# A change to a kernel

A Trainium2 kernel in raw Bass. Each change is traced through the code before it is run; then its result is given, and at the end why.

## The inputs

From the reference program:

~~~python
D_MODEL = 1024
BATCH = 1
SEQ = 256
DEPTH = 2
N_EVEN = (DEPTH + 1) // 2
N_ODD = DEPTH // 2
DIFF_HEADS = 4
DIFF_QK_DIM = 64
DIFF_V_DIM = 2 * DIFF_QK_DIM
ATTN_Q_BLOCK = 128
MOBA_HEADS = 4
MOBA_HEAD_DIM = 128
MOBA_BLOCK = 256
MOBA_TOPK = 3
MOBA_Q_CHUNK = 64
DIFF_QK_W = DIFF_HEADS * 2 * DIFF_QK_DIM
DIFF_V_W = DIFF_HEADS * DIFF_V_DIM
MOBA_W = MOBA_HEADS * MOBA_HEAD_DIM
HY_IN_W = 2 * DIFF_QK_W + DIFF_V_W + 3 * MOBA_W
HY_MIX_W = DIFF_V_W + MOBA_W
GLA_HEADS = 4
GLA_K_W = D_MODEL // 2
GLA_V_W = D_MODEL
GLA_DK = GLA_K_W // GLA_HEADS
GLA_DV = GLA_V_W // GLA_HEADS
GLA_GATE_RANK = 16
GLA_GATE_NORM = 16.0
GLA_CHUNK = 64
GLA_IN_W = 2 * GLA_K_W + 2 * GLA_V_W + GLA_GATE_RANK
D_FF = 4 * D_MODEL
ROPE_THETA = 10000.0
LN_EPS = 1e-5
RMS_EPS = 1e-5
DEEPNORM_ALPHA = (2 * DEPTH) ** 0.25
DEEPNORM_BETA = (8 * DEPTH) ** -0.25
N_MIXERS = 2
N_ATTN_LAYERS = (DEPTH + 1) // 2
N_POOL_LAYERS = DEPTH // 2
GRID_W = 64
EPS = 1e-6
HEAD_DIM = 64
N_KV_HEADS = 4
def setup_inputs(seed=0):
    out = dict(first_inputs(seed))
    for name, value in second_inputs(seed + 1).items():
        if name != "x":
            out[name + "_2"] = value
    return out
def setup_inputs(seed=0):
    import zlib
    import numpy as np
    out = dict(_drawn_inputs(seed))
    spreads = {}
    factors = {'diff_subln': 8.0,
     'gla_b_gate': 8.0,
     'gla_norm': 8.0,
     'attn_norm_2': 3.687,
     'attn_q_gain_2': 8.0,
     'attn_k_gain_2': 7.687,
     'xattn_norm_2': 7.551,
     'mem_norm_2': 5.282,
     'ffn_conv_b_2': 2.941}
    for name, (base, spread) in spreads.items():
        noise = np.random.default_rng([zlib.crc32(name.encode()), seed]).standard_normal(out[name].shape)
        drawn = base * np.exp(spread * noise) if base else spread * noise
        out[name] = jnp.asarray(drawn.astype(out[name].dtype))
    for name, factor in factors.items():
        out[name] = (out[name] * factor).astype(out[name].dtype)
    return out
~~~

## The kernel

This version passes the check below. Parts that the changes do not touch are left out, as marked.

~~~python
from contextlib import ExitStack
import numpy as np
import concourse.bass as bass
from concourse import mybir
from concourse.alu_op_type import AluOpType as ALU
ACT = mybir.ActivationFunctionType
AX = mybir.AxisListType.X
F32 = mybir.dt.float32
F32R = mybir.dt.float32r
BF16 = mybir.dt.bfloat16
U8 = mybir.dt.uint8
P = 128
D = 1024
T = 256
TT = T // P
KT = D // P
# ... lines 17 to 57 left out
class Stage:
    slabs = frees = readies = 0
    def __init__(self, n, evacs, readies=0, prep=4):
        self.s0, self.f0, self.r0 = Stage.slabs, Stage.frees, Stage.readies
# ... lines 62 to 66 left out
FILL_BANK = (7, 4, 5, 7, 4, 6, 6, 7, 7, 7)
def plan():
    Stage.slabs = Stage.frees = Stage.readies = 0
    st = {}
    def fill(gap):
        st["fill" + gap] = Stage(FILL_GAPS.count(gap), 0, 0, 0)
    st["hy_in"] = Stage(12, 12, 6)
    st["hy_out"] = Stage(4, 0, 2)
    fill("A")
    st["ffn0"] = Stage(2 * SQ_GROUPS, SQ_GROUPS)
    fill("B")
    st["gla"] = Stage(13, 5 + 8, 4)
    fill("C")
    st["gla_out"] = Stage(4, 0, 2)
    fill("D")
    st["ffn1"] = Stage(2 * SQ_GROUPS, SQ_GROUPS)
    fill("E")
    st["qkv"] = Stage(6, 6, 3)
    fill("F")
    st["wo"] = Stage(4, 0, 2)
    fill("G")
    for i in range(2):
        if i:
            st["kv1"] = Stage(6, 2 + 2, 2, 0)
        st[f"xq{i}"] = Stage(4, 4)
        st[f"xo{i}"] = Stage(4, 0, 2)
        if i == 0:
            fill("H")
# ... lines 95 to 99 left out
NORMS = ["mem", "hy_heads", "ln_mix0", "ln_ffn0", "gla_heads", "ln_mix1", "ln_ffn1", "attn", "qk_k", "qk_q0", "qk_q1",
         "xattn0", "ffn0", "pool", "xattn1", "ffn1", "final"]
PREPS = ["hy_in", "hy_out", "ffn0", "gla", "gla_out", "ffn1", "qkv", "wo", "xq0", "xo0", "conv0", "xq1", "xo1", "conv1"]
XNS = ["hy_heads", "gla_heads", "attn", "xattn0", "ffn0", "pool", "xattn1", "ffn1", "final"]
# ... lines 104 to 116 left out
def build(nc, d):
    st, S = plan()
    out = d["out"]
    with ExitStack() as ctx:
# ... lines 121 to 127 left out
        xhl = sb("xhl", [P, KT, 2, T], F32R)
        mT = sb("mT", [P, KT, 2, T], F32R)
        X = sb("X", [P, TT, D])
        xn = sb("xn", [P, TT, D])
# ... lines 132 to 177 left out
        xflat = xn[:, :, :].rearrange("p t d -> p (t d)")
# ... lines 179 to 184 left out
        kd = xn[:, 0, :].rearrange("p (t n) -> p t n", t=TT)
        maskbf, identbf = bfc[:, 0:P], bfc[:, P:2 * P]
        lam_in = ar(HY_PT, 4, 64)
        xk = ar(XA_K, KT, T)
# ... lines 189 to 210 left out
        bank_free = sem("bank_free")
# ... lines 212 to 235 left out
        xn_ready = sem("xn_ready")
# ... lines 237 to 241 left out
        blk_dve = sem("blk_dve")
# ... lines 243 to 298 left out
        pmix_done = sem("pmix_done")
# ... lines 300 to 309 left out
        QK_PAIRS = [("gqa", t, j) for t in range(TT) for j in range(4)]
        XA_PAIRS = [("x", t, j) for j in range(2) for t in range(TT)]
        Q_HY, Q_QK = 0, len(HY_PAIRS)
        Q_XA = [Q_QK + len(QK_PAIRS), Q_QK + len(QK_PAIRS) + len(XA_PAIRS)]
        SCALE = {"diff": 64 ** -0.5, "moba": 128 ** -0.5, "gqa": 64 ** -0.5, "x": 256 ** -0.5}
        HY_FILLS = [(None, 0), (None, 2), ("diff", 0), ("diff", 2)] + [(None, b) for b in (8, 10, 12, 14)]
        QK_FILLS = [(None, b) for b in (8, 10, 0, 2, 4, 6)]
        def cols(kind, j):
            return {"diff": 2 * j, "moba": 8 + 2 * j, "gqa": 4 * j, "x": 2 * j}[kind]
        def key_pairs(kind, j):
            if j < 2:
                return qk[:, 4 + 2 * j:6 + 2 * j, :]
            return xn[:, 1, :].rearrange("p (b t) -> p b t", t=T)[:, 2 * (j - 2):2 * (j - 2) + 2, :]
# ... lines 323 to 344 left out
        def _(sp):
# ... lines 346 to 358 left out
            sp.wait_ge(xn_ready, xn_count("final", 0))
            sp.dma_start(out[0, 0:P, :], xn[:, 0, :]).then_inc(out_done, 16)
            for c in range(2):
                cs = slice(c * CH, (c + 1) * CH)
                sp.wait_ge(out_half, c + 1)
                sp.dma_start(out[0, P:T, cs], xn[:, 1, cs]).then_inc(out_done, 16)
            sp.wait_ge(out_done, 16 * 3)
        @block.gpsimd
        def _(pool):
# ... lines 368 to 432 left out
            for lv in range(1, len(LEVELS) + 2):
                s = (LEVELS + [P])[lv - 1]
                b2, e2 = two(ar(GL_B, 4, T), s), two(gE[:, lv % 2], s)
                mid = b2[:, :, 0, s - 1:s].to_broadcast([P, 4 * T // (2 * s), s])
                if lv >= 3:
                    pool.wait_ge(zlev_ready, lv - 2)
                ins = nc.gpsimd.tensor_tensor(e2[:, :, 0, :], mid, b2[:, :, 0, :], ALU.subtract)
                if s < P:
                    ins = nc.gpsimd.tensor_tensor(e2[:, :, 1, :], b2[:, :, 1, :], mid, ALU.subtract)
                ins.then_inc(d_ready, 1)
            norm("gla_heads", 4, 1.0 / 256, EPS_RMS1)
            pool.wait_ge(xn_ready, xn_count("gla_heads"))
# ... lines 445 to 469 left out
            norm("xattn0", 1, 1.0 / D, EPS_RMS2)
            pool.wait_ge(xn_ready, xn_count("xattn0"))
# ... lines 472 to 474 left out
            pool.wait_ge(xn_ready, xn_count("ffn0"))
# ... lines 476 to 480 left out
            pool.wait_ge(xn_ready, xn_count("pool"))
# ... lines 482 to 485 left out
            pool.wait_ge(xn_ready, xn_count("xattn1"))
# ... lines 487 to 498 left out
        def _(act):
# ... lines 500 to 511 left out
            def prep(name, base=0, ts=range(TT)):
                for t in ts:
                    for half in range(2):
                        act.wait_ge(tr_done, 4 * PREPS.index(name) + 2 * t + half + 1)
                        nc.scalar.activation(xh[:, 4 * half:4 * half + 4, t * P:(t + 1) * P], bank4(tr_bank(t, half, base, name)), ACT.Copy)\
                            .then_inc(xh_done, 1)
# ... lines 518 to 523 left out
            def copy_low(stage, j, dst, bank, scale=1.0):
                act.wait_ge(slab_used, stage.s0 + j + 1)
                nc.scalar.activation(dst, halves(bank)[1], ACT.Copy, scale=scale).then_inc(q_low, 1)
# ... lines 527 to 532 left out
            def rms_stats(src, w, v, ts=range(TT), junk=xn):
# ... lines 534 to 541 left out
            def fill_out(gap, k=0):
                i = FILL_GAPS.index(gap) + k
                l, kind, j = FILLS[i]
                act.wait_ge(slab_used, st["fill" + gap].s0 + k + 1)
# ... lines 546 to 548 left out
                nc.scalar.activation(dst, bank2(FILL_BANK[i]), ACT.Copy).then_inc(fill_done, 1)
# ... lines 550 to 559 left out
            def blocks(base, fills, bank=4, fs=None):
                for f in fs or range(0, len(fills), 2):
                    kind, n = fills[f]
                    act.wait_ge(blk_T, base + f + 1)
                    if kind:
                        for a in range(2):
                            kp = key_pairs(kind, n + a)
                            for u in range(2):
                                hs = slice(64 * u, 64 * u + 64)
                                ins = nc.scalar.activation(kp[hs, u, :], bank2(bank + f % 4)[hs, a, :], ACT.Copy)
                    else:
                        ins = nc.scalar.activation(qk[:, n:n + 2, :], bank2(bank + f % 4), ACT.Copy)
                    ins.then_inc(blk_act, 1)
# ... lines 573 to 625 left out
            def conv(name, l, base, cbase):
# ... lines 627 to 630 left out
                def mid(part, dst, ft, e, i):
                    act.wait_ge(bank_free, at(i, 8, stage.f0 + 4 + e + 1))
# ... lines 633 to 637 left out
                def group(g, i=None):
# ... lines 639 to 643 left out
                    mid(0, cg[:, g % 2], 2 * g, 2 * g, i)
# ... lines 645 to 651 left out
                    mid(1, cv[:, g % 2], FT2 + 2 * g, 2 * g + 1, i)
# ... lines 653 to 700 left out
            blocks(0, HY_FILLS, fs=(0, 2))
            splits(g, 10, 12)
            blocks(0, HY_FILLS, fs=(4, 6))
# ... lines 704 to 758 left out
            for t in range(TT):
                rv = ar(A_NAT, TT, 2048)[:, t, D:2 * D]
                act.wait_ge(bank_free, g.f0 + 4 + 5 + 8)
# ... lines 762 to 765 left out
            for t in range(TT):
                act.wait_ge(go_ready, t + 1)
                for hp in range(2):
                    ins = nc.scalar.activation(xn[:, t, hp * CH:(hp + 1) * CH], ps[t + 2 * hp][:, :], ACT.Square)
# ... lines 770 to 784 left out
            def keys(j):
                copy_b(st["kv1"], j, xk[:, 4 + 2 * j:6 + 2 * j, :])
# ... lines 787 to 806 left out
            for c, (h0, nh) in enumerate(QK_HEADS):
                splits(g, 2 * c, 2 * c + 2)
                copy_a(g, (c, 2 * c), lambda t: nat[:, t, QKV_COLS[c]:QKV_COLS[c] + CH], base=4)
                for t in range(TT):
                    e = 2 * c + t
                    act.wait_ge(bank_free, g.f0 + 4 + e + 1)
                    if e >= 2:
                        act.wait_ge(var_ready, norm_count("qk_k", 0) + e - 2)
                    nc.scalar.activation(ar(QK_SQ, 2, CH)[:, e % 2, 0:64 * nh], nat[:, t, 64 * h0:64 * (h0 + nh)], ACT.Square).then_inc(sq_done, 1)
                if c == 1:
                    blocks(8, QK_FILLS, 0, (0,))
            blocks(8, QK_FILLS, 0, (2,))
            splits(st["fillF"], 0, 1)
            def exps_q(k):
                _, t, j = QK_PAIRS[k]
                q = Q_QK + k
                act.wait_ge(nb_ready, q + 1)
                if k >= 2:
                    act.wait_ge(pT_ready, q - 1)
                sc = score_bank("gqa", k % 2, T)
                for u in range(4):
                    h = 4 * j + u
                    ins = nc.scalar.activation(ar(QK_P, 2, 4, T)[:, k % 2, u, :], sc[:, u // 2, u % 2, :], ACT.Exp, bias=nb[:, t, h:h + 1],
                                               scale=qsc[:, t, 0, h:h + 1], accum_out=rs[:, t, h:h + 1])
                ins.then_inc(exp_done, 1)
            for k in range(len(QK_PAIRS)):
                exps_q(k)
# ... lines 834 to 841 stand in the diff
            splits(st["wo"], 0, 1)
            prep("wo", ts=(1,))
            mem_prep(1)
            splits(st["wo"], 1, 2)
            rms_stats(X, x_ready, x_at("wo"), (0,))
            splits(st["wo"], 2, 3)
            rms_stats(X, x_ready, x_at("wo"), (1,))
            for l in range(2):
                if l == 0:
                    splits(st["wo"], 3, 4)
                    splits(st["fillG"], 0, 1)
                    prep("xq0")
                    fill_out("G")
                g = st[f"xq{l}"]
                def queries(j):
                    copy_low(g, j, qk[:, 2 * j:2 * j + 2, :], 2 * j, SCALE["x"])
                def exps_x(k):
                    _, t, j = XA_PAIRS[k]
                    q = Q_XA[l] + k
# ... lines 861 to 896 left out
                if l == 0:
                    g = st["kv1"]
                    rms_stats(X, x_ready, x_at("conv0"))
                    for j in range(2):
                        splits(g, j, j + 1)
                        keys(j)
                    for b in range(4):
                        act.wait_ge(pmix_ready, b + 1)
                        nc.scalar.activation(mix[:, 2 * b:2 * b + 2, :], bank2(4 + b), ACT.Copy).then_inc(pmix_done, 1)
# ... lines 906 to 916 left out
            nc.scalar.activation(xn[:, 1, 0:CH], X[:, 1, 0:CH], ACT.Square, scale=D ** -0.5, accum_out=var[:, 1, 0:1])
            act.wait_ge(x_ready, x_count("conv1"))
            nc.scalar.activation(xn[:, 1, CH:D], X[:, 1, CH:D], ACT.Square, scale=D ** -0.5, accum_out=var[:, 1, 1:2]).then_inc(var_ready, 1)
        @block.vector
        def _(dve):
# ... lines 922 to 936 left out
            def prep(name, base=0, ts=range(TT)):
                for t in ts:
                    for half in range(2):
                        dve.wait_ge(xh_done, 4 * PREPS.index(name) + 2 * t + half + 1)
                        part = slice(4 * half, 4 * half + 4), slice(t * P, (t + 1) * P)
                        nc.vector.tensor_tensor(xl[:, part[0], part[1]], bank4(tr_bank(t, half, base, name)), xh[:, part[0], part[1]].bitcast(F32),
                                                ALU.subtract).then_inc(bank_free, 1)
            def add_low(k, dst, bank, scale=1.0):
                dve.wait_ge(q_low, k + 1)
                nc.vector.scalar_tensor_tensor(dst, halves(bank)[0], scale, dst, ALU.mult, ALU.add).then_inc(bank_free, 1)
# ... lines 947 to 994 left out
            def ln_ffn(l, f):
                w = wait_ffn(st[f"ffn{l}"].s0 + 2 * SQ_GROUPS, f)
                gg, bb = gain(f"ln_ffn_g{l}"), gain(f"ln_ffn_b{l}")
                for t in range(TT):
# ... lines 999 to 1007 left out
                    step(nc.vector.scalar_tensor_tensor(xn[:, t, :], X[:, t, :], nmean[:, t:t + 1], gg, ALU.add, ALU.mult))
                    sync()
                    dve.wait_ge(rstd_ready, norm_count(f"ln_ffn{l}", t))
                    nc.vector.scalar_tensor_tensor(X[:, t, :], xn[:, t, :], rstd[:, t, 0:1], bb, ALU.mult, ALU.add).then_inc(x_ready, 1)
# ... lines 1012 to 1050 left out
            def rms_apply(name, gain_name, src=X, dst=xn, done=xn_ready, ts=range(TT)):
# ... lines 1052 to 1055 left out
            def blocks(base, fills, bank=4, fs=None):
                for f in fs or range(1, len(fills), 2):
                    kind, n = fills[f]
                    dve.wait_ge(blk_T, base + f + 1)
                    if kind:
                        for a in range(2):
                            kp = key_pairs(kind, n + a)
                            for u in range(2):
                                hs = slice(64 * u, 64 * u + 64)
                                ins = nc.vector.tensor_copy(kp[hs, u, :], bank2(bank + f % 4)[hs, a, :])
                    else:
                        ins = nc.vector.tensor_copy(qk[:, n:n + 2, :], bank2(bank + f % 4))
                    ins.then_inc(blk_dve, 1)
# ... lines 1069 to 1117 left out
            def ffn(name, base, lbase):
# ... lines 1119 to 1121 left out
                def group(g, i=None):
# ... lines 1123 to 1125 left out
                    dve.wait_ge(bank_free, at(i, TURN // 2, stage.f0 + 4 + g + 1))
# ... lines 1127 to 1260 left out
            dve.wait_ge(bank_free, g.f0 + 4 + 4)
            for t in range(TT):
                rope(nat[:, t, 0:1024], xn[:, 0, :], 16, 32, rope_d[0][:, t, :], rope_d[1][:, t, :]).then_inc(rope_done, 1)
# ... lines 1264 to 1266 left out
            dve.wait_ge(bank_free, g.f0 + 4 + 8)
            for t in range(TT):
                rope(nat[:, t, 1024:2048], xn[:, 0, :], 8, 64, rope_m[0][:, t, :], rope_m[1][:, t, :]).then_inc(rope_done, 1)
# ... lines 1270 to 1273 left out
            blocks(0, HY_FILLS, fs=(1, 3))
            splits(g, 10, 11)
            blocks(0, HY_FILLS, fs=(5, 7))
# ... lines 1277 to 1280 left out
            def moba_out(t):
# ... lines 1282 to 1284 left out
                return heads_out(xn[:, t, CH:D], ps[out_bank("moba", t, 0)][:, :], 8, 4, P, t)
# ... lines 1286 to 1289 left out
            def diff_out(t):
                dve.wait_ge(rstd_ready, norm_count("hy_heads", t))
                dst = xn[:, t, 0:CH].rearrange("p (h w) -> p h w", w=P)
                step(nc.vector.tensor_tensor(dst, bank4(out_bank("diff", t, 0)), rstd[:, t, 0:4].unsqueeze(2).to_broadcast([P, 4, P]), ALU.mult))
                sync()
                nc.vector.tensor_tensor(dst, dst, subln[:, :].unsqueeze(1).to_broadcast([P, 4, P]), ALU.mult).then_inc(xn_ready, 1)
# ... lines 1296 to 1330 left out
            dve.wait_ge(bank_free, g.f0 + 9)
# ... lines 1332 to 1359 left out
            def gla_sums(t):
                dve.wait_ge(sq_done, TT + t + 1)
                nc.vector.tensor_reduce(var[:, t, 0:4], xn[:, t, :].rearrange("p (h w) -> p h w", w=T), AX, ALU.add).then_inc(var_ready, 1)
            gla_sums(0)
            for t in range(TT):
                dve.wait_ge(rstd_ready, norm_count("gla_heads", t))
                for hp in range(2):
                    step(nc.vector.tensor_tensor(xn[:, t, hp * CH:(hp + 1) * CH].rearrange("p (h w) -> p h w", w=T), bank2(t + 2 * hp),
# ... lines 1368 to 1370 left out
                nc.vector.tensor_tensor(xn[:, t, :], xn[:, t, :], ar(A_NAT, TT, 2048)[:, t, D:2 * D], ALU.mult).then_inc(xn_ready, 1)
# ... lines 1372 to 1434 left out
            for c in (1, 2):
# ... lines 1436 to 1439 left out
                for t in range(TT):
                    dve.wait_ge(bank_free, g.f0 + 4 + 2 * c + t + 1)
# ... lines 1442 to 1444 left out
                if c == 1:
                    blocks(8, QK_FILLS, 0, (1,))
                else:
                    query_scales("qk_q0", 0)
                for t in range(TT):
                    head_sums(c, t)
            blocks(8, QK_FILLS, 0, (3,))
            def most_q(k):
                _, t, j = QK_PAIRS[k]
                dve.wait_ge(scores_ready, Q_QK + k + 1)
                most = mx[:, t, 4 * j:4 * j + 4]
                step(nc.vector.tensor_reduce(most.rearrange("p (j u) -> p j u", u=2), score_bank("gqa", k % 2, T), AX, ALU.max))
                sync()
                nc.vector.tensor_tensor(nb[:, t, 4 * j:4 * j + 4], most, qsc[:, t, 1, 4 * j:4 * j + 4], ALU.mult).then_inc(nb_ready, 1)
            def turn_q(k):
                _, t, j = QK_PAIRS[k]
                dve.wait_ge(exp_done, Q_QK + k + 1)
                nc.vector.reciprocal(rr[:, t, 4 * j:4 * j + 4], rs[:, t, 4 * j:4 * j + 4]).then_inc(q_sums, 1)
            def copy_q(k):
                dve.wait_ge(pT_ready, Q_QK + k + 1)
                if k >= 2:
# ... lines 1466 to 1476 stand in the diff
            for k in range(3, len(QK_PAIRS)):
                most_q(k)
                turn_q(k - 1)
                copy_q(k - 2)
                if k == 6:
                    prep("wo", ts=(0,))
            splits(st["fillF"], 1, 2)
            turn_q(7)
            copy_q(6)
            copy_q(7)
            splits(st["wo"], 0, 1)
            mem_apply(1)
            prep("wo", ts=(1,))
            mem_prep(1)
            residual_rms(st["wo"], "xattn0", "xattn_norm0")
            for l in range(2):
                if l == 0:
                    prep("xq0")
# ... lines 1495 to 1498 left out
                def most_x(k):
                    _, t, j = XA_PAIRS[k]
                    dve.wait_ge(scores_ready, Q_XA[l] + k + 1)
                    nc.vector.tensor_reduce(nb[:, t, 2 * j:2 * j + 2], bank2(k % 2), AX, ALU.max, negate=True).then_inc(nb_ready, 1)
                def turn_x(k):
                    _, t, j = XA_PAIRS[k]
                    dve.wait_ge(exp_done, Q_XA[l] + k + 1)
                    nc.vector.reciprocal(rr[:, t, 2 * j:2 * j + 2], rs[:, t, 2 * j:2 * j + 2]).then_inc(x_sums, 1)
                def copy_x(k):
                    dve.wait_ge(pT_ready, Q_XA[l] + k + 1)
# ... lines 1509 to 1515 left out
                for j in range(3):
                    splits(st[f"xq{l}"], j, j + 1)
# ... lines 1518 to 1521 left out
                splits(st[f"xq{l}"], 3, 4)
# ... lines 1523 to 1567 left out
                if l == 0:
# ... lines 1569 to 1572 left out
                    for t in range(TT):
                        for c in range(2):
                            cs = slice(c * CH, (c + 1) * CH)
                            dve.wait_ge(py_ready, 2 * t + c + 1)
                            step(nc.vector.tensor_tensor(xn[:, t, cs], ps[2 * t + c][:, :], gs[:, cs], ALU.mult))
                            sync()
                            ins = nc.vector.tensor_tensor(X[:, t, cs], X[:, t, cs], xn[:, t, cs], ALU.add)
# ... lines 1580 to 1588 left out
            for c in range(2):
                cs = slice(c * CH, (c + 1) * CH)
                nc.vector.scalar_tensor_tensor(xn[:, 1, cs], X[:, 1, cs], rstd[:, 1, 0:1], gg[:, cs], ALU.mult, ALU.mult).then_inc(out_half, 1)
        @block.tensor
        def _(pe):
            def slab(s, i=None, step=0):
                pe.wait_ge(wl_ready, at(i, step, s + 1))
            def prep(src, w, v, base=0, warm=0, ts=range(TT), pairs=None):
                for t in ts:
                    if t and warm:
                        stay_warm(warm, 4)
                    pe.wait_ge(w, v(t))
                    for half in range(2):
                        for k in range(4):
                            c = (4 * half + k) * P
                            ins = nc.tensor.transpose(ps[tr_bank(t, half, base, pairs)][:, k * P:(k + 1) * P], src[:, t, c:c + P], ident)
                        ins.then_inc(tr_done, 1)
            def stay_warm(n, bank):
                for _ in range(n):
                    nc.tensor.matmul(ps[bank][:, :], zero_bf[:, 0:P], zero_bf[:, :], start=True, stop=True)
            def chunk_a(stage, c, j, free=None, base=0, between=None, x=(xh, xl)):
                for half in range(2):
# ... lines 1611 to 1616 left out
                    for t, ks in ((0, (0, 1)), (1, (0, 1)), (0, (2, 3)), (1, (2, 3))) if s < 2 else [(t, range(4)) for t in range(TT)]:
                        if s < 2 and (t, ks[0]) == (0, 2):
                            slab(s)
                        if half == 0:
                            pe.wait_ge(bank_free, (stage.f0 if free is None else free) + 2 * c + t + 1)
                        if free is None and c == 0:
                            pe.wait_ge(bank_free, stage.f0 + (4 if half else 2 * t + 1))
                        o = ps[base + 2 * (c % 2) + t][:, :]
                        ts = slice(t * P, (t + 1) * P)
                        for k in ks:
# ... lines 1627 to 1629 left out
                            ins = nc.tensor.matmul(o, x[1][:, kt, ts], wa[:, k, :], start=False, stop=(kt == KT - 1))
# ... lines 1631 to 1635 left out
            def project_heads(stage, in_first, in_last=None):
                for t in range(TT):
                    ts = slice(t * P, (t + 1) * P)
                    for half in range(2):
                        for c in range(2):
# ... lines 1641 to 1646 left out
                            for k in range(4):
                                kt = 4 * half + k
                                if t == 0 and c == 0 and k % 2 == 0:
                                    pe.wait_ge(bank_free, stage.f0 + kt // 2 + 1)
                                nc.tensor.matmul(o, xh[:, kt, ts], wa[:, k, :], start=(kt == 0), stop=False)
                                nc.tensor.matmul(o, xh[:, kt, ts], wb[:, k, :], start=False, stop=False)
                                ins = nc.tensor.matmul(o, xl[:, kt, ts], wa[:, k, :], start=False, stop=(kt == KT - 1))
# ... lines 1654 to 1659 left out
            def project_out(stage, src, w, v, between=None, first=True):
                if first:
                    prep(src, w, v, ts=(0,))
                for t in range(TT):
                    ts = slice(t * P, (t + 1) * P)
                    for c in range(2):
                        for half in range(2):
# ... lines 1667 to 1672 left out
                            if c == 0:
                                pe.wait_ge(bank_free, stage.f0 + 2 * t + half + 1)
                            wa, wb = pair(s, CH)
                            o = ps[2 * c + t][:, :]
                            for k in range(4):
                                kt = 4 * half + k
                                nc.tensor.matmul(o, xh[:, kt, ts], wa[:, k, :], start=(kt == 0), stop=False)
                                nc.tensor.matmul(o, xh[:, kt, ts], wb[:, k, :], start=False, stop=False)
                                ins = nc.tensor.matmul(o, xl[:, kt, ts], wa[:, k, :], start=False, stop=(kt == KT - 1))
                            if t == 1:
                                ins.then_inc(slab_used, 1)
                        if t == 0:
                            ins.then_inc(bank_ready, 1)
            def mem_prep(l):
                pe.wait_ge(mem_normed, 2 * l + 2)
                for t in range(TT):
                    for half in range(2):
                        for k in range(4):
# ... lines 1691 to 1697 stand in the diff
                    if a and mid:
# ... lines 1699 to 1715 stand in the diff
                for t in range(TT):
                    if t and mid:
# ... lines 1718 to 1723 stand in the diff
                ins.then_inc(slab_used, 1)
            def slab_up(s, bank, tiles=(0, 1), i=None, step=0, stage=None):
                slab(s, i, step)
                wa, wb = pair(s, T)
                if stage:
                    pe.wait_ge(bank_free, stage.f0 + 2)
                for a in tiles:
                    o = bank2(bank)[:, a, :]
                    cs = slice(a * P, (a + 1) * P)
                    for kt in range(KT):
                        if stage and a == tiles[0] and kt % 4 == 0:
                            pe.wait_ge(xh_done, 4 * stage.prep + 3 + kt // 4)
                        nc.tensor.matmul(o, wa[:, kt, cs], xh[:, kt, :], start=(kt == 0), stop=False)
                        nc.tensor.matmul(o, wb[:, kt, cs], xh[:, kt, :], start=False, stop=False)
                    for kt in range(KT):
                        if stage and a == tiles[0] and kt % 4 == 0:
                            pe.wait_ge(bank_free, stage.f0 + 3 + kt // 4)
                        ins = nc.tensor.matmul(o, wa[:, kt, cs], xl[:, kt, :], start=False, stop=(kt == KT - 1))
                ins.then_inc(slab_used, 1)
            def slab_wide(s, bank, i=None, step=0, stage=None):
                slab(s, i, step)
                wa, wb = pair(s, T)
                if stage:
                    pe.wait_ge(bank_free, stage.f0 + 2)
                for a in range(2):
                    if stage and a:
                        pe.wait_ge(bank_free, stage.f0 + 3)
                    for kt in range(KT):
                        if stage and a == 0 and kt % 4 == 0:
                            pe.wait_ge(xh_done, 4 * stage.prep + 3 + kt // 4)
                        nc.tensor.matmul(ps[bank + a][:, 0:T], wb[:, kt, a * P:(a + 1) * P], xh[:, kt, :], start=(kt == 0), stop=False,
                                         skip_group_check=True)
                for a in range(2):
                    for kt in range(KT):
                        if stage and a == 0 and kt % 4 == 0:
                            pe.wait_ge(bank_free, stage.f0 + 3 + kt // 4)
                        ins = nc.tensor.matmul(ps[bank + a], wa[:, kt, a * P:(a + 1) * P], xhl[:, kt, :, :], start=False, stop=(kt == KT - 1),
# ... lines 1761 to 1780 left out
            def ffn(name, base, fills):
                stage = st[name]
                s0 = stage.s0
                def up(g, i=None):
                    if g:
                        pe.wait_ge(bank_free, at(i, TURN // 2, stage.f0 + g + 3))
# ... lines 1787 to 1817 left out
            def conv(name, base):
                stage = st[name]
                s0 = stage.s0
                def up(g, i=None):
                    s = s0 + 3 * g - 1 if g else s0
                    for a in range(2):
                        pe.wait_ge(bank_free, at(i, 8, stage.f0 + 2 * g + a + 3 if g else stage.f0 + 2 + 2 * a))
# ... lines 1825 to 1845 left out
                def tile_high(e, a, t):
                    wa = pair(s0 + e, T)[0]
                    ts = slice(t * P, (t + 1) * P)
                    for kt in range(KT):
                        ins = nc.tensor.matmul(bank2(2 * e + a)[:, :, ts], wa[:, kt, a * P:(a + 1) * P], xhl[:, kt, :, ts], start=False,
                                               stop=t == 1 and kt == KT - 1, skip_group_check=True)
                    return ins
                def tile_low(e, t):
                    wb = pair(s0 + e, T)[1]
                    ts = slice(t * P, (t + 1) * P)
                    for a in range(2):
                        for kt in range(KT):
                            nc.tensor.matmul(bank2(2 * e + a)[:, 0, ts], wb[:, kt, a * P:(a + 1) * P], xh[:, kt, ts], start=False, stop=False,
                                             skip_group_check=True)
                def up_by_token():
                    open_up(0, 2)
                    pe.wait_ge(wh_ready, s0 + 2)
                    pe.wait_ge(bank_free, stage.f0 + 2)
# ... lines 1864 to 1871 left out
                    prep(xn, xn_ready, xn_at("ffn1"), base=4, ts=(1,))
# ... lines 1873 to 1875 left out
                    for e in range(2):
                        tile_low(e, 1)
                        pe.wait_ge(bank_free, stage.f0 + 4)
# ... lines 1879 to 1896 left out
                    down(g - 1)
                last_down_slab()
            def blocks_done(base, fills):
                pe.wait_ge(blk_act, (base + 1) // 2 + (len(fills) + 1) // 2)
                pe.wait_ge(blk_dve, (base + 1) // 2 + len(fills) // 2)
            def blocks(base, fills, src, w, v, warm=0, warm_at=0, bank=4, fs=None):
                ea = (base + 1) // 2
                fs = fs or range(len(fills))
                for f in fs:
                    if f == warm_at:
                        stay_warm(warm, 0 if bank else 7)
                    pe.wait_ge(w, v(f))
                    if base == 0 and f == 3:
                        pe.wait_ge(cw_done, 1)
                    if f >= 4:
                        pe.wait_ge(blk_act if f % 2 == 0 else blk_dve, ea + (f - 4) // 2 + 1)
                    for a in range(2):
                        for t in range(TT):
                            ins = nc.tensor.transpose(bank2(bank + f % 4)[:, a, t * P:(t + 1) * P], src(2 * f + a, t), ident)
# ... lines 1916 to 1923 stand in the diff
                    nc.tensor.matmul(bank2(bank)[:, :, ts], identbf, maskbf.unsqueeze(1).to_broadcast([P, 2, P]), start=True, stop=False, skip_group_check=True)
                if kind == "diff":
                    ins = nc.tensor.matmul(both, qk[:, j, ts], key_pairs(kind, j)[:, :, 0:w], start=False, stop=True, skip_group_check=True)
                elif kind == "gqa":
                    for a in range(2):
                        for u in range(2):
                            hs = slice(64 * u, 64 * u + 64)
                            ins = nc.tensor.matmul(both[:, a, u, :], qk[hs, 2 * j + a, ts], qk[hs, 8 + j, :], start=True, stop=True)
                else:
                    for u in range(2):
                        o = bank2(bank)[:, u, 0:w]
# ... lines 1935 to 1940 stand in the diff
                                ins = nc.tensor.matmul(o, qk[:, b, ts], kb, start=(k == 0), stop=(k == 1))
                ins.then_inc(scores_ready, 1)
            ndiff = [0]
            copied = [0, 0]
            def probs_T(q, kind, t, j):
                w = width(kind, t)
                p = ar(pbuf(kind)[0], 2, 2, T)[:, q % 2]
                if kind == "diff":
                    ndiff[0] += 1
                    pe.wait_ge(diff_w, ndiff[0])
                else:
                    pe.wait_ge(exp_done, q + 1)
                for u in range(1 if kind == "diff" else 2):
                    for k in range(w // P):
                        c = u * w + k * P
                        o = ps[ring(kind) + q % 2][:, c:c + P]
                        ins = nc.tensor.transpose(o, p[:, u, k * P:(k + 1) * P], ident)
                ins.then_inc(pT_ready, 1)
            def values(q, kind, t, j, v):
# ... lines 1960 to 1966 left out
                bank = ps[out_bank(kind, t, j)]
                for u in range(1 if kind == "diff" else 2):
                    h = j if kind == "diff" else 2 * j + u
                    if kind == "diff":
                        o, vc, vw = bank[:, j * P:(j + 1) * P], 2048 + j * P, P
                    else:
                        o, vc, vw = bank[:, h * P:(h + 1) * P], 2560 + h * P, P
# ... lines 1974 to 1977 left out
            def probs_q(k):
                pe.wait_ge(p_norm, k + 1)
                if k:
                    pe.wait_ge(q_copied, k)
                p = ar(QK_P, 2, 4, T)[:, k % 2]
                for u in range(4):
                    for b in range(TT):
                        c = u * T + b * P
                        ins = nc.tensor.transpose(ps[4 + c // CH][:, c % CH:c % CH + P], p[:, u, b * P:(b + 1) * P], ident)
                ins.then_inc(pT_ready, 1)
            def values_q(k, v):
                _, t, j = QK_PAIRS[k]
                pe.wait_ge(q_copied, k + 2)
                if t:
                    pe.wait_ge(bank_free, st["wo"].f0 + 1 + j // 2)
# ... lines 1993 to 2015 left out
            def xn_at(name):
                return lambda t: xn_count(name, t)
# ... lines 2018 to 2036 left out
            def hy_blocks(fs):
                blocks(0, HY_FILLS, lambda b, t: nat[:, t, b * P:(b + 1) * P], rope_done, lambda f: 2 if f < 4 else 4, warm_at=None, fs=fs)
            def first_scores(half):
                if half == 0:
                    hy_blocks(range(4, 8))
                    pe.wait_ge(bank_free, st["hy_in"].f0 + 4 + 10)
# ... lines 2043 to 2046 left out
            pe.wait_ge(bank_free, st["hy_in"].f0 + 4 + 12)
            blocks_done(0, HY_FILLS)
            attention(HY_PAIRS, Q_HY, nat, started=2, before_last=lambda: prep(xn, xn_ready, xn_at("hy_heads"), ts=(0,), pairs="hy_out"))
            project_out(st["hy_out"], xn, xn_ready, xn_at("hy_heads"), first=False)
            fill("A", mid=lambda: prep(X, x_ready, x_at("mix0"), ts=(0,)))
# ... lines 2052 to 2054 left out
            fill("B", mid=lambda: prep(X, x_ready, x_at("ffn0"), ts=(0,)))
# ... lines 2056 to 2060 left out
            pe.wait_ge(bank_free, g.f0 + 5)
# ... lines 2062 to 2065 left out
            pe.wait_ge(bank_free, g.f0 + 6)
# ... lines 2067 to 2072 left out
            pe.wait_ge(bank_free, g.f0 + 7)
            slab_wide(g.s0 + 4, 2)
            def level(lv):
# ... lines 2076 to 2078 left out
                if lv == 0:
                    pe.wait_ge(bank_free, g.f0 + 9)
# ... lines 2081 to 2096 left out
            pe.wait_ge(bank_free, g.f0 + 8)
            for c in range(4):
                chunk_a(g, c, 5 + 2 * c, free=g.f0 + 5, between=lambda half: level(2 * c + half))
# ... lines 2100 to 2102 left out
            pe.wait_ge(bank_free, g.f0 + 4 + 5 + 8)
# ... lines 2104 to 2113 left out
            fill("C", mid=lambda: prep(xn, xn_ready, xn_at("gla_heads"), ts=(0,)))
            project_out(st["gla_out"], xn, xn_ready, xn_at("gla_heads"), first=False)
            fill("D", mid=lambda: prep(X, x_ready, x_at("mix1"), ts=(0,)))
            prep(X, x_ready, x_at("mix1"), ts=(1,))
            ffn("ffn1", SQ_GROUPS, 4)
            pe.wait_ge(mean_ready, TT + 1)
            fill("E")
            fill("E", 1, mid=lambda: prep(xn, xn_ready, xn_at("attn"), ts=(0,)))
            prep(xn, xn_ready, xn_at("attn"), ts=(1,))
            nat = ar(A_NAT, TT, 1536)
            def qk_blocks(fs, warm=0, bank=0):
                blocks(8, QK_FILLS, lambda b, t: kd[:, t, b * P:(b + 1) * P] if b < 4 else nat[:, t, (b - 4) * P:(b - 3) * P],
                       rope_done, lambda f: 4 + 2 * (f // 2 + 1), warm=warm, warm_at=None, bank=bank, fs=fs)
            for c in range(3):
                if c == 2:
                    qk_blocks(range(2))
                pe.wait_ge(fill_done, 5 + min(c, 1))
                chunk_a(st["qkv"], c, 2 * c, base=4)
            pe.wait_ge(bank_free, st["qkv"].f0 + 4 + 4)
            def scores_q(k):
                if k >= 2:
                    pe.wait_ge(exp_done, Q_QK + k - 1)
                scores(Q_QK + k, k % 2, *QK_PAIRS[k])
            def first_quad():
# ... lines 2138 to 2154 stand in the diff
            pe.wait_ge(fill_done, 8)
            values_q(0, nat)
            probs_q(2)
            scores_q(5)
            probs_q(3)
            scores_q(6)
            values_q(2, nat)
            probs_q(4)
            scores_q(7)
            probs_q(5)
            def last_pairs(at):
                if at == (0, 0, 0):
                    pe.wait_ge(exp_done, Q_QK + 7)
                if at == (0, 0, 1):
                    values_q(4, nat)
                    probs_q(6)
                if at == (0, 1, 0):
                    probs_q(7)
                if at == (0, 1, 1):
                    values_q(6, nat)
                if at == (1, 0, 1):
                    pe.wait_ge(bank_free, st["wo"].f0 + 4)
                    mem_prep(1)
            project_out(st["wo"], None, None, None, last_pairs, first=False)
# ... lines 2179 to 2186 stand in the diff
                    pe.wait_ge(x_norm, len(XA_PAIRS) * l + k + 1)
                    p = ar(XA_P, 2, 2, T)[:, k % 2]
                    for u in range(2):
                        for b in range(TT):
                            c = u * T + b * P
                            ins = nc.tensor.transpose(ps[2 + k % 2][:, c:c + P], p[:, u, b * P:(b + 1) * P], ident)
                    ins.then_inc(pT_ready, 1)
                def values_x(j):
                    v = ar(XA_V, TT, D)
                    pT = ar(XA_PT, 2, CH)
                    pe.wait_ge(x_copied, len(XA_PAIRS) * l + 2 * j + 2)
                    if j == 0:
                        pe.wait_ge(bank_free, g.f0 + 4 + 3)
                    for h in range(2 * j, 2 * j + 2):
                        for e in range(2):
                            o = bank2(4 + h)[:, e, :].rearrange("p (t s) -> p t s", s=P)
                            for b in range(TT):
                                c = (h % 2) * T + b * P
                                ins = nc.tensor.matmul(o, v[:, b, h * T + e * P:h * T + (e + 1) * P], pT[:, :, c:c + P], start=(b == 0), stop=(b == TT - 1))
# ... lines 2206 to 2223 left out
                if l == 0:
                    project_heads(st["xo0"], lambda: values_x(1))
                    fill("H", mid=lambda: prep(xn, xn_ready, xn_at("ffn0"), ts=(0,)))
                    prep(xn, xn_ready, xn_at("ffn0"), ts=(1,))
                else:
                    project_heads(st["xo1"], lambda: values_x(1), lambda: prep(xn, xn_ready, xn_at("ffn1"), base=4, ts=(0,)))
                conv(f"conv{l}", 2 * SQ_GROUPS + CV_GROUPS * l)
                if l == 0:
                    for j in range(2):
                        keys(st["kv1"].s0 + j, j)
                    M = ar(PO_M, TT, 4 * T)
                    pe.wait_ge(pool_loaded, 32)
                    for t in range(TT):
                        pe.wait_ge(xn_ready, xn_count("pool", t))
                    for ct in range(KT):
                        for t in range(TT):
                            lo, hi = (0, P + POOL_REACH) if t == 0 else (P - POOL_REACH, T)
                            ins = nc.tensor.matmul(bank2(4 + ct // 2)[:, ct % 2, lo:hi], xn[:, t, ct * P:(ct + 1) * P],
                                                   M[:, t, (ct // 2) * T + lo:(ct // 2) * T + hi], start=(t == 0), stop=(t == 1),
                                                   skip_group_check=True)
# ... lines 2244 to 2252 stand in the diff
                                                       start=(k == 0), stop=(k == 1))
                            if gr % 2:
                                ins.then_inc(py_ready, 1)
                    def queries_T(half):
                        if half == 0:
                            prep(xn, xn_ready, xn_at("xattn1"))
                    for c in range(2):
                        chunk_a(st["kv1"], c, 2 + 2 * c, free=st["kv1"].f0 - 2, base=4, x=(mT[:, :, 0, :], mT[:, :, 1, :]),
                                between=queries_T if c else None)
def constants():
    f = np.float32
    def rope(dim):
        inv = (f(1.0) / (f(10000.0) ** (np.arange(0, dim, 2, dtype=f) / f(dim)))).astype(f)
        ang = np.arange(T, dtype=f)[:, None] * inv[None, :]
        c, s = np.cos(ang), np.sin(ang)
        return np.concatenate([c, c], 1), np.concatenate([-s, s], 1)
    def axial():
        row = np.repeat(np.arange(T // 64, dtype=f), 64)
# ... lines 2271 to 2289 left out
    for gr, w in enumerate(POOL_WINDOWS):
        for t in range(T):
            lo, hi = max(t - w // 2, 0), min(t + w - w // 2, T)
            pool[lo:hi, gr, t] = f(1.0) / f(hi - lo)
            pool[t, gr, t] -= f(1.0)
    return {"c_table": np.ascontiguousarray(table), "c_levels": np.ascontiguousarray(levels), "c_pool": pool.reshape(T, 4 * T)}
def slabs(a):
    def cols(w, n0):
        return [w[:, n0:n0 + T].reshape(KT, P, T)]
# ... lines 2299 to 2312 left out
    def fills(gap):
        got = []
        for i, g in enumerate(FILL_GAPS):
            if g == gap:
# ... lines 2317 to 2341 left out
    out += fills("F")
    for c in range(2):
        out += chunk(paired, c * CH)
    out += fills("G")
# ... lines 2346 to 2372 left out
        for kind in ("mix", "ffn"):
# ... lines 2374 to 2389 left out
~~~

## The check

Each version is built for the chip and then run in the instruction-level simulator with its race detector on. The run must end, and the outputs must be finite and agree with the reference within bounds. A version can fail by a data race, a semaphore race, a deadlock, NaN or inf, wrong values, a read of memory that it has not written, or a refusal by the build. The simulator fills memory that was never written with NaN and refuses most reads of bytes that still belong to an earlier tile.

## Change 1, to the kernel above

~~~diff
--- before.py
+++ after.py
@@ -834,8 +834,9 @@
                 if k == 0:
                     fill_out("F")
                     blocks(8, QK_FILLS, 4, (4,))
+                if k == 1:
                     splits(st["fillF"], 1, 2)
-                if k == 1:
+                if k == 2:
                     fill_out("F", 1)
                 if k == 5:
                     prep("wo", ts=(0,))
@@ -1466,11 +1467,11 @@
                     dve.wait_ge(tr_done, 4 * PREPS.index("wo") + k // 2)
                 nc.vector.tensor_copy(gqa_pT(k), pall[:, 4:6, :].rearrange("p b s -> p (b s)")).then_inc(q_copied, 1)
             most_q(0)
+            most_q(1)
+            blocks(8, QK_FILLS, 4, (5,))
+            turn_q(0)
             splits(st["fillF"], 0, 1)
-            turn_q(0)
-            blocks(8, QK_FILLS, 4, (5,))
             query_scales("qk_q1", 8)
-            most_q(1)
             most_q(2)
             turn_q(1)
             copy_q(0)
@@ -1691,7 +1692,7 @@
                             c = (4 * half + k) * P
                             ins = nc.tensor.transpose(ps[4 + t + 2 * half][:, k * P:(k + 1) * P], mem[l][:, t, c:c + P], ident)
                         ins.then_inc(mem_T, 1)
-            def keys(s, bank, mid=None):
+            def keys(s, bank, mid=None, late=None):
                 slab(s)
                 wa, wb = pair(s, T)
                 for a in range(2):
@@ -1699,17 +1700,19 @@
                         mid()
                     o, cs = bank2(bank)[:, a, :], slice(a * P, (a + 1) * P)
                     for kt in range(KT):
+                        if a and late and kt == KT // 2:
+                            late()
                         nc.tensor.matmul(o, wa[:, kt, cs], mT[:, kt, 0, :], start=(kt == 0), stop=False)
                         nc.tensor.matmul(o, wa[:, kt, cs], mT[:, kt, 1, :], start=False, stop=False)
                         ins = nc.tensor.matmul(o, wb[:, kt, cs], mT[:, kt, 0, :], start=False, stop=(kt == KT - 1))
                 ins.then_inc(slab_used, 1)
-            def fill(gap, k=0, mid=None):
+            def fill(gap, k=0, mid=None, late=None):
                 i = FILL_GAPS.index(gap) + k
                 l, kind, j = FILLS[i]
                 s = st["fill" + gap].s0 + k
                 pe.wait_ge(mem_lo, 4 * (l + 1))
                 if kind == "k":
-                    keys(s, FILL_BANK[i], mid)
+                    keys(s, FILL_BANK[i], mid, late)
                     return
                 slab(s)
                 wa, wb = pair(s, T)
@@ -1718,6 +1721,8 @@
                         mid()
                     o, ts = bank2(FILL_BANK[i])[:, t, :], slice(t * P, (t + 1) * P)
                     for kt in range(KT):
+                        if t and late and kt == KT // 2:
+                            late()
                         nc.tensor.matmul(o, mT[:, kt, 0, ts], wa[:, kt, :], start=(kt == 0), stop=False)
                         nc.tensor.matmul(o, mT[:, kt, 0, ts], wb[:, kt, :], start=False, stop=False)
                         ins = nc.tensor.matmul(o, mT[:, kt, 1, ts], wa[:, kt, :], start=False, stop=(kt == KT - 1))
@@ -1916,8 +1921,6 @@
                     ins.then_inc(blk_T, 1)
             def scores(q, bank, kind, t, j):
                 w = width(kind, t)
-                if kind == "x":
-                    pe.wait_ge(bank_free, st[f"xq{int(q >= Q_XA[1])}"].f0 + 4 + 2 * (j + 1))
                 ts = slice(t * P, (t + 1) * P)
                 both = score_bank(kind, bank, w)
                 if kind in ("diff", "moba"):
@@ -1935,6 +1938,7 @@
                         if kind == "moba":
                             ins = nc.tensor.matmul(o, qk[:, 8 + 2 * j + u, ts], qk[:, 12 + 2 * j + u, 0:w], start=False, stop=True, skip_group_check=True)
                         else:
+                            pe.wait_ge(bank_free, st[f"xq{int(q >= Q_XA[1])}"].f0 + 4 + 2 * j + u + 1)
                             for k in range(2):
                                 b = 2 * (2 * j + u) + k
                                 kb = kv_out[:, b, :] if q >= Q_XA[1] and b < 2 else xk[:, b, :]
@@ -2138,17 +2142,18 @@
                 pe.wait_ge(blk_act, 4 + 2)
                 pe.wait_ge(blk_dve, 4 + 1)
                 scores_q(0)
-            def second_quad():
-                pe.wait_ge(blk_dve, 4 + 2)
-                scores_q(1)
+            def third_quad():
                 pe.wait_ge(blk_act, 4 + 3)
                 scores_q(2)
+            def first_probs():
+                blocks_done(8, QK_FILLS)
+                probs_q(0)
             qk_blocks(range(2, 4))
             fill("F", mid=first_quad)
+            pe.wait_ge(blk_dve, 4 + 2)
+            scores_q(1)
             qk_blocks(range(4, 6), bank=4)
-            fill("F", 1, mid=second_quad)
-            blocks_done(8, QK_FILLS)
-            probs_q(0)
+            fill("F", 1, mid=third_quad, late=first_probs)
             scores_q(3)
             probs_q(1)
             scores_q(4)
@@ -2179,8 +2184,8 @@
             for l in range(2):
                 g = st[f"xq{l}"]
                 if l == 0:
-                    fill("G", mid=lambda: prep(xn, xn_ready, xn_at("xattn0"), ts=(0,)))
-                    prep(xn, xn_ready, xn_at("xattn0"), ts=(1,))
+                    fill("G", mid=lambda: prep(xn, xn_ready, xn_at("xattn0"), ts=(0,)),
+                         late=lambda: prep(xn, xn_ready, xn_at("xattn0"), ts=(1,)))
                 def scores_x(k):
                     scores(Q_XA[l] + k, k % 2, *XA_PAIRS[k])
                 def probs_x(k):
@@ -2244,9 +2249,10 @@
                         if ct % 2:
                             ins.then_inc(pmix_ready, 1)
                     pe.wait_ge(bank_free, st["kv1"].f0 + 2)
-                    pe.wait_ge(pmix_done, 4)
                     for t in range(TT):
                         for gr in range(4):
+                            if t == 0:
+                                pe.wait_ge(pmix_done, gr + 1)
                             o = ps[2 * t + gr // 2][:, (gr % 2) * T:(gr % 2 + 1) * T]
                             for k in range(2):
                                 ins = nc.tensor.matmul(o, mix[:, 2 * gr + k, t * P:(t + 1) * P], ar(PO_W, 8, T)[:, 2 * gr + k, :],
~~~

### Trace

1. The hunks, in order.
- Scalar loop: `splits(st["fillF"], 1, 2)` moves from k == 0 to k == 1, and `fill_out("F", 1)` from k == 1 to k == 2. Touches `slab_used`, `fill_done`, bank `FILL_BANK[i]`.
- Vector: the order becomes `most_q(0)`, `most_q(1)`, block 5, `turn_q(0)`, `splits(fillF, 0, 1)`, `query_scales("qk_q1", 8)`, `most_q(2)`. Touches `nb_ready`, `blk_dve`, `q_sums`, `qsc`, `mx`.
- `keys` and `fill` gain a `late` hook, called at kt == 4 of the second half.
- `scores`, kind "x": one `bank_free` wait becomes one wait per head u.
- PE, GQA: `scores_q(1)` moves ahead of `qk_blocks(range(4, 6), bank=4)`. `scores_q(2)` becomes the `mid` of fill F1, and `probs_q(0)` becomes its `late`.
- Fill G: the t = 1 prep of xattn0 becomes `late`.
- Pool projection: `pmix_done >= 4` becomes `gr + 1` per group.

2. Banks. `FILL_BANK` has ten entries. The waits `fill_done >= 5` and `>= 6` after the two E fills place E at indices 4 and 5. The wait `fill_done >= 8` after F places F at 6 and 7, so G is 8 and H is 9. F0 uses bank 6, F1 bank 7 and G bank 7.
`qk_blocks` with bank=4 writes `bank + f % 4`: f = 4 goes to bank 4 and f = 5 to bank 5. `probs_q` writes `ps[4 + c // CH]` with c up to 896, so banks 4 and 5 for CH = 512.
`score_bank` is left out. Four heads of 256 fp32 need two banks per k % 2, which fits banks 0 to 3.

3. Does `probs_q(0)` inside fill F1 disturb the open accumulation group? The Trainium skill's page "PSUM — Partial Sum Buffer" says a first matmul clears written-bits only in its own bank. The group lives in bank 7 and the transposes go to banks 4 and 5, so the bits of bank 7 survive.
The readers of the f = 4 and f = 5 blocks in banks 4 and 5 are waited for by `blocks_done(8, QK_FILLS)`: `blk_act >= 4 + 3 = 7` and `blk_dve >= 4 + 3 = 7`. Those are the last QK copies on each engine, and the call is still directly before `probs_q(0)`.

4. `scores_q(1)` earlier. Pair k = 1 is t = 0, j = 1. It reads `qk[hs, 2 + a]` and `qk[hs, 9]`. Fill f = 1 writes blocks 10 and 11, f = 0 writes 8 and 9, and f = 3 writes 2 and 3.
`blk_dve >= 6` covers f = 1 and f = 3. The earlier `blk_act >= 6` in `first_quad` covers f = 0 and f = 2. All earlier readers of banks 0 to 3 (f = 0..3) are therefore finished, and the wait is kept in front of the matmuls.
`scores_q(2)` reads blocks 4 and 5 (f = 4), covered by `blk_act >= 7`. It reuses the banks of k = 0 after `exp_done >= Q_QK + 1`. That exp waited on `nb_ready`, which follows the reduce in `most_q(0)`.

5. Does `most_q(1)` now read `qsc` before it is written? It reads `qsc[:, t, 1, 4:8]`, and it now runs before `query_scales("qk_q1", 8)`. Earlier, `query_scales("qk_q0", 0)` ran at c == 2. The offsets 0 and 8 over 16 query heads (2 × 4 pairs of 4 heads) give q0 heads 0..7 and q1 heads 8..15.
So k = 0 and k = 1 (heads 0..3 and 4..7) belong to q0. The first user of head 8 is `most_q(2)`, which still follows `query_scales("qk_q1", 8)`. The body of `query_scales` is left out. `exps_q(2)` reads `qsc[:, t, 0, 8:12]` after `nb_ready >= Q_QK + 3`, which comes from `most_q(2)`.

6. Deadlock, PE up to F1's `mid`. Fill F0 needs `slab(s)`, which waits on `wl_ready`. The Vector `splits(fillF, 0, 1)` now comes after `turn_q(0)`, which waits on exp 0, which needs `scores_q(0)`, which sits inside fill F0.
If that Vector call produced F0's `wl_ready`, the program would hang. In the passing code it follows `most_q(0)`, which already waits on `scores_q(0)` inside F0, after `slab(s)`. So it cannot be F0's producer. The Vector `splits(fillF, 1, 2)` likewise sits after `most_q(7)`, long after F1. The Vector index therefore runs ahead: (fillF, 0) serves a slab after F0, F1 at the earliest, and (fillF, 1) serves a later slab. The body of `splits` is left out.

7. Chain for slab F1, if (fillF, 0) serves it. The Vector call needs `most_q(1)`, met by `scores_q(1)` before F1. It needs block 5 (`blk_T`), issued before F1, and exp 0.
On Scalar, `splits(fillF, 1, 2)` now follows `exps_q(1)`. If the Scalar index ran without lookahead, F1 would depend on exp 1. Exp 1 needs only `nb_ready >= Q_QK + 2` from `most_q(1)`, which comes second on Vector and waits on `scores_q(1)`. It has no `pT_ready` wait since k < 2. None of this lies behind F1, so either reading resolves.
The PE wait in `blocks` for f = 4 and f = 5 is `ea + 1 = 5` on each counter, which is already met.

8. Chain inside F1. `third_quad` needs `blk_act >= 7`, issued by Scalar at k == 0 after `fill_out("F")`. F0's `slab_used` is already posted by then.
`first_probs` needs `p_norm >= 1`. Its producer is left out, and it sits behind `q_sums` from `turn_q(0)`, which now precedes the split.
Scalar `exps_q(2)` waits for `pT_ready >= q - 1 = Q_QK + 1`, posted by `probs_q(0)` inside F1. `fill_out("F", 1)` now follows `exps_q(2)` and waits for F1's end, which needs nothing from exp 2. PE waits on `fill_done >= 8` only after `scores_q(4)`.

9. Between F1 and `fill_done >= 8`. `scores_q(3)` needs exp 1. `probs_q(1)` needs `p_norm >= 2` and `q_copied >= 1`, from `turn_q(1)` and `copy_q(0)` after `most_q(2)`. `scores_q(4)` needs `exp_done >= Q_QK + 3`, that is exp 2, which comes before `fill_out("F", 1)` on Scalar. Each wait has a producer that does not pass through PE's later work.
Bank 7 is read by Scalar after `slab_used` and is next reused after the `fill_done >= 8` wait.

10. Cross-attention scores. The old value was f0 + 4 + 2(j + 1). The new values are f0 + 5 and f0 + 6 for j = 0, and f0 + 7 and f0 + 8 for j = 1.
Head h = 2j + u reads b = 2h and 2h + 1. `queries(h)` writes `qk[:, 2h:2h + 2]`, and its `add_low` posts `bank_free` f0 + 4 + h + 1, which matches exactly.
Is the score bank still in use? Scores go to `bank2(k % 2)`, banks 0 and 1. Query 0 occupied bank 0 through `halves`, and at most bank 1 with it, and its last reader posts f0 + 5. Query 1 starts at bank 2. The u = 0 write therefore cannot meet a reader.

11. Fill G `late`. The t = 1 prep transposes now come inside the open bank-7 group, with base 0. `tr_bank` is left out. With base 0 and four (t, half) cases, the banks are 0 to 3, against base=4 used elsewhere for 4 to 7.
The prep keeps its wait on `xn_ready` for xattn0, t = 1. That count follows the residual that reads wo banks 1 and 3, and it needs only Scalar `rms_stats`, which precedes `prep("xq0")` and `fill_out("G")`. The `tr_done` order is unchanged.

12. Pool projection. Group gr reads `mix[:, 2gr + k]`, written by copy b = gr, so the waits 1..4 match. Outputs go to `ps[0..3]` and the Scalar copies read banks 4..7, so no bank is shared. At t = 1 all four waits have passed. The `bank_free` wait for the keys in banks 0 and 1 is kept.

13. Weighing. No printed line shows a cycle, an unordered access or a read of unwritten memory. The riskiest new access is `probs_q(0)` writing banks 4 and 5 in the middle of fill F1, closed by `blocks_done(8, QK_FILLS)` in `first_probs`. Remaining uncertainty lies in `splits`, `tr_bank` and the `p_norm` producer, which are left out. The forecast is a pass.

Verdict before the run: it passes the check (chance of passing: 77 in 100).

### Result

The version passed the check. It also gave the right result on a Trainium2 chip.

## Why change 1 passed

A near version deadlocked:

~~~text
DeadlockException: Deadlock detected!
simulate(): machine quiescent with 63 timeline(s) still parked — deadlock:
  core 0 I-1614: parked on SemWait { wait: SyncWait { sync_type: semaphore, id: 111, ant_name: Some("tr_done"), wait_mode: sem_ge_imm, wait_value: Some(35), wait_reg: None }, receive_overhead_ns: 8 }
  core 0 I-298: parked on SemWait { wait: SyncWait { sync_type: semaphore, id: 108, ant_name: Some("slab_used"), wait_mode: sem_ge_imm, wait_value: Some(117), wait_reg: None }, receive_overhead_ns: 0 }
[cut]
~~~

From that version to this one:

~~~diff
--- before.py
+++ after.py
@@ -1693,5 +1693,5 @@
                             ins = nc.tensor.transpose(ps[4 + t + 2 * half][:, k * P:(k + 1) * P], mem[l][:, t, c:c + P], ident)
                         ins.then_inc(mem_T, 1)
-            def keys(s, bank, mid=None):
+            def keys(s, bank, mid=None, late=None):
                 slab(s)
                 wa, wb = pair(s, T)
@@ -1701,4 +1701,6 @@
                     o, cs = bank2(bank)[:, a, :], slice(a * P, (a + 1) * P)
                     for kt in range(KT):
+                        if a and late and kt == KT // 2:
+                            late()
                         nc.tensor.matmul(o, wa[:, kt, cs], mT[:, kt, 0, :], start=(kt == 0), stop=False)
                         nc.tensor.matmul(o, wa[:, kt, cs], mT[:, kt, 1, :], start=False, stop=False)
@@ -1711,5 +1713,5 @@
                 pe.wait_ge(mem_lo, 4 * (l + 1))
                 if kind == "k":
-                    keys(s, FILL_BANK[i], mid)
+                    keys(s, FILL_BANK[i], mid, late)
                     return
                 slab(s)
~~~

The fragile point is that two pieces of PE work now exist only as `late` callbacks: `first_probs` in fill F1, and the t = 1 `prep` of xattn0 in fill G. The rule comes from the code. `fill` has two paths, and for `kind == "k"` it calls `keys` and returns, so both paths must call `late`. This version holds through `keys(s, FILL_BANK[i], mid, late)` and the `late()` call inside `keys`.

The near version passed only `mid` to `keys`. Its message shows a wait for `tr_done` at 35. Scalar's `prep` waits for `4 * PREPS.index(name) + 2 * t + half + 1`, and "xq0" has index 8, so 35 = 32 + 2 + 0 + 1, which is t = 1, half 0. Those are the transposes in G's `late`. They were never issued, and `tr_done` stopped at 34.

`FILLS` is left out, but the stop implies that G takes the `keys` path. F1 does not, since reaching `prep("xq0")` requires `probs_q(0)`. The `slab_used` wait at 117 is likely for the first `xq0` slab, whose matmuls need that same prep.

In the earlier passing kernel that prep was a plain call after `fill("G")`. The correct run on the chip supports this version separately from the simulator.

The trace in hindsight. Steps 6 to 9 and 11 decided it, and their semaphore counts recount correctly. The trace missed the nearest risk: it never asked which path of `fill` G and F1 take. Step 11's "`tr_done` order is unchanged" holds only because `late` reaches `keys`, which step 1 merely lists.

Step 11 is false in "needs only Scalar `rms_stats`": GpSimd's `norm("xattn0", 1, 1.0 / D, EPS_RMS2)` also serves that norm. Step 5's "2 × 4 pairs of 4 heads" does not give 16: the 2 counts token tiles, and the 16 query heads are 4 values of j with 4 heads each. Its head ranges are right.

Steps 2, 5, 6, 7, 8, 10 and 11 rested on left-out lines: `score_bank`, `query_scales`, `splits`, the `p_norm` producer, the `add_low` calls and `tr_bank`. The pass settles those doubts: no cycle, no reported race, correct values.

To carry over. When work that posts a semaphore moves from a plain call into a callback argument, follow the argument through every branch of the receiving function, early returns included. Then recount the semaphore to confirm that each awaited value is still reached.
